# A change to a kernel

A Trainium2 kernel in Tile. Each change is traced through the code before it is run; then its result is given, and at the end why.

## The inputs

From the reference program:

~~~python
D_MODEL = 1024
BATCH = 1
SEQ = 256
DEPTH = 1
M_HEADS = 4
M_HEAD_DIM = D_MODEL // (2 * M_HEADS)
M_CHUNK = 64
CONV_W = 4
A_HEADS = 8
A_KV_GROUPS = 2
A_HPG = A_HEADS // A_KV_GROUPS
A_HEAD_DIM = D_MODEL // (2 * A_HEADS)
CMP_BLOCK = 32
CMP_STRIDE = 16
SEL_BLOCK = 64
SEL_TOP_N = 16
WINDOW = 512
Q_BLOCK = 128
FORCED_BONUS = 1e3
NUM_BUCKETS = 32
MAX_DISTANCE = 128
N_EXPERTS = 32
TOP_K = 4
D_EXPERT = D_MODEL
SWIGLU_LIMIT = 7.0
SWIGLU_ALPHA = 1.702
EXPERT_ROWS = 128
EPS = 1e-6
D_MIX = M_HEADS * M_HEAD_DIM + A_HEADS * A_HEAD_DIM
SPLIT_SIZES = (
    M_HEADS * M_HEAD_DIM,
    M_HEADS * M_HEAD_DIM,
    M_HEADS * M_HEAD_DIM,
    M_HEADS * M_HEAD_DIM,
    M_HEADS,
    M_HEADS,
    A_HEADS * A_HEAD_DIM,
    A_KV_GROUPS * A_HEAD_DIM,
    A_KV_GROUPS * A_HEAD_DIM,
    A_KV_GROUPS * A_HEAD_DIM,
    A_KV_GROUPS * A_HEAD_DIM,
    A_KV_GROUPS * A_HEAD_DIM,
    A_KV_GROUPS * A_HEAD_DIM,
    A_HEADS * 3,
)
D_IN = sum(SPLIT_SIZES)
DEPTH_2 = 2
def setup_inputs(seed=0):
    out = dict(first_inputs(seed))
    for name, value in second_inputs(seed + 1).items():
        if name != "x":
            out[name + "_2"] = value
    return out
def setup_inputs(seed=0):
    import zlib
    import numpy as np
    out = dict(_drawn_inputs(seed))
    spreads = {}
    factors = {'g_post_ffn': 3.16,
     'pos_cmp_k': 8.0,
     'b_router': 3.717,
     'b_up': 8.0,
     'b_down': 8.0,
     'q_norm_g_2': 8.0,
     'k_norm_g_2': 7.055,
     'lambda_q1_2': 3.279,
     'subln_g_2': 4.251,
     'b_rg_2': 8.0,
     'b_ig_2': 8.0,
     'rec_norm_g_2': 3.858,
     'norm_ffn_g_2': 3.72}
    for name, (base, spread) in spreads.items():
        noise = np.random.default_rng([zlib.crc32(name.encode()), seed]).standard_normal(out[name].shape)
        drawn = base * np.exp(spread * noise) if base else spread * noise
        out[name] = __import__('jax').numpy.asarray(drawn.astype(out[name].dtype))
    for name, factor in factors.items():
        out[name] = (out[name] * factor).astype(out[name].dtype)
    return out
~~~

## The kernel

This version passes the check below. Parts that the changes do not touch are left out, as marked.

~~~python
import math
from contextlib import ExitStack
import numpy as np
import concourse.bass as bass
import concourse.tile as tile
from concourse import mybir
F32 = mybir.dt.float32
F32R = mybir.dt.float32r
BF16 = mybir.dt.bfloat16
I32 = mybir.dt.int32
AF = mybir.ActivationFunctionType
ALU = mybir.AluOpType
AX = mybir.AxisListType
PSUM = bass.MemoryType.PSUM
DRAM = bass.MemoryType.DRAM
P = 128
T1 = 256
D = 1024
KT = 8
NE = 32
EPS = 1e-6
NEG = -1.0e30
NMETA = 16
T2 = T1 + NMETA
DFF = 2816
NW = 4
NWX = 1
# ... lines 28 to 38 stand in the diff
CO = {}
_o = 0
for _n, _w in COLS:
    CO[_n] = (_o, _w)
    _o += _w
NCOL = _o
CONST = [("cos", T2), ("sin", T2), ("rot", 128)]
KO = {}
_o = 0
for _n, _w in CONST:
    KO[_n] = (_o, _w)
    _o += _w
NCONST = _o
def _bucket(n):
    n = np.maximum(n, 0)
    nf = np.maximum(n, 1).astype(np.float32)
    large = 16 + (np.log(nf / np.float32(16)) / np.float32(math.log(128 / 16)) * np.float32(16)).astype(np.int32)
    large = np.minimum(large, 31)
    return np.where(n < 16, n, large)
def _shape_constants():
    k = np.zeros((P, NCONST), np.float32)
    def put(name, a):
        o, w = KO[name]
        k[: a.shape[0], o : o + w] = a
    inv = np.float32(500000.0) ** (-np.arange(0, 16, 2, dtype=np.float32) / np.float32(16))
    ang = np.arange(T2, dtype=np.float32)[:, None] * inv[None, :]
    cos = np.ones((P, T2), np.float32)
    sin = np.zeros((P, T2), np.float32)
    rot = np.zeros((P, P), np.float32)
# ... lines 68 to 75 left out
    put("cos", cos)
    put("sin", sin)
    put("rot", rot)
# ... lines 79 to 84 left out
def _tiles(w, n):
    kk, cc = w.shape[0] // P, w.shape[1] // P
    return _lay(w.reshape(kk, P, cc // n, n, P).transpose(2, 1, 3, 0, 4).reshape(cc // n, P, n * kk * P))
def _col(v):
    return v.reshape(-1, P).T
def host_layout(i):
    i = {k: np.asarray(v) for k, v in i.items()}
    o = {}
    x = i["x"][0]
    o["x"] = _lay(x.reshape(2, P, D).transpose(1, 0, 2))
    o["xT"] = _lay(x.T.reshape(KT, P, T1).transpose(1, 0, 2))
    o["kc"] = _shape_constants()
    cols = np.zeros((P, NCOL), np.float32)
# ... lines 98 to 104 stand in the diff
    put("g_pre_mix", _col(i["g_pre_mix"][0]))
    put("conv", i["conv_qk"][0].reshape(4, 8, P).transpose(2, 1, 0).reshape(P, 32))
    put("bi", i["b_gates"][0][:4, None])
    put("bf", i["b_gates"][0][4:, None])
    put("posk", i["pos_cmp_k"][0].reshape(16, P).T)
    put("posv", i["pos_cmp_v"][0].reshape(16, P).T)
    for l in range(2):
        put("norm_mix", _col(i["norm_mix_g_2"][l]), 8 * l)
        put("norm_ffn", _col(i["norm_ffn_g_2"][l]), 8 * l)
        put("qg", np.concatenate([i["q_norm_g_2"][l]] * 2)[:, None], l)
        put("kg", np.concatenate([i["k_norm_g_2"][l]] * 2)[:, None], l)
        put("subg", i["subln_g_2"][l][:, None], l)
        put("conv2", i["conv_w_2"][l].reshape(4, 4, P).transpose(2, 1, 0).reshape(P, 16), 16 * l)
        put("conv2b", _col(i["conv_b_2"][l]), 4 * l)
        put("brg", _col(i["b_rg_2"][l]), 4 * l)
        put("big", _col(i["b_ig_2"][l]), 4 * l)
        put("lru", _col(i["lru_L_2"][l]), 4 * l)
        put("recg", _col(i["rec_norm_g_2"][l]), 4 * l)
        for n, nm in enumerate(("lambda_q1_2", "lambda_k1_2", "lambda_q2_2", "lambda_k2_2")):
            put("lam", i[nm][l][:, None], 4 * l + n)
# ... lines 125 to 131 left out
    ig = np.concatenate([w[:, 2048:2052], np.zeros((D, 28), np.float32), w[:, 2052:2056]], 1)
# ... lines 133 to 136 left out
    oh = np.zeros((32, 384), np.float32)
    oh[_bucket(255 - np.arange(256)), np.arange(256)] = 1.0
    o["relb"] = np.concatenate([oh, i["rel_bias"]], 1)
    o["grow"] = _lay(np.concatenate([i["g_post_mix"], i["g_pre_ffn"], i["g_post_ffn"]], 0))
# ... lines 141 to 144 left out
    wup = i["w_up"][0].reshape(NE, 2, 4, P, 2, 1024).transpose(0, 4, 1, 3, 2, 5).reshape(NE, 4, P, 4096)
    wdn = i["w_down"][0].reshape(NE, 2, 4, P, 1024).transpose(0, 1, 3, 2, 4).reshape(NE, 2, P, 4096)
# ... lines 147 to 154 left out
    for l in range(2):
# ... lines 156 to 159 left out
        gu.append(_tiles(np.concatenate(parts, 1), 4))
# ... lines 161 to 165 left out
class Kernel:
# ... lines 167 to 170 left out
    def ps(self, name, w=512):
        return self.pp.tile([P, 512], F32, name=name, tag="ps")
    def rsqrt(self, pool, x, shape, name):
# ... lines 174 to 178 left out
        for _ in range(3):
# ... lines 180 to 198 left out
    def col(self, name, i=0, n=None):
        o, w = CO[name]
        return self.cols[:, o + i : o + i + (1 if n is None else n)]
    def build(self):
        tc, nc, d = self.tc, self.nc, self.d
        with ExitStack() as st:
# ... lines 205 to 212 left out
            with ExitStack() as s1:
                self.wx = s1.enter_context(tc.tile_pool(name="wx", bufs=NWX, side="right"))
                self.pb1 = s1.enter_context(tc.tile_pool(name="b1", bufs=1, side="right"))
# ... lines 216 to 220 left out
                with tc.tile_pool(name="post", bufs=1, reuse_waits="tile") as pm:
                    self.after_moe(pm)
            self.block2()
    def constants(self):
        nc, d, kp = self.nc, self.d, self.kp
        self.hT2 = kp.tile([P, KT, T2], F32, name="hT2")
        self.xT = self.hT2[:, :, 0:T1]
        nc.sync.dma_start(self.xT, d["xT"])
        self.cols = kp.tile([P, NCOL], F32, name="cols")
        nc.scalar.dma_start(self.cols, d["cols"])
        self.relb = self.pc.tile([32, 392], F32, name="relb")
        nc.gpsimd.dma_start(self.relb, d["relb"])
        self.bada = self.pb1.tile([12, 512], F32, name="bada")
        nc.scalar.dma_start(self.bada, d["bada"])
        self.ident = kp.tile([P, P], F32, name="ident")
        nc.gpsimd.memset(self.ident, 0.0)
        nc.gpsimd.affine_select(self.ident, self.ident, pattern=[[-1, P]], compare_op=ALU.not_equal,
# ... lines 238 to 244 stand in the diff
        done = i = 0
        for it in items:
            if callable(it):
                it()
                continue
            while done < min(len(prods), i + 1 + lead):
                src, _, eng = prods[done]
                src = src()
                n = src.shape[-1]
                hi = ph.tile([P, 128 * nk], F32R, name=f"wh{self.npc}", tag="whi")
                lo = ph.tile([P, 128 * nk], F32R, name=f"wl{self.npc}", tag="wlo")
                self.npc += 1
                self.split(hi[:, :n], lo[:, :n], src, eng)
                parts[done] = (hi, lo)
# ... lines 259 to 261 left out
    def lin_f(self, key, off, nk, xs, then, eng=None, m=P, step=8):
        nc = self.nc
        S = {}
        def prod(k0, k1):
            def f(hi, lo):
                if k0 == 0:
                    S["po"] = self.ps(f"ps_lin{self.nlin}")
                    self.nlin += 1
                po = S["po"]
                xh, xl = xs()
                nn = xh[0].shape[-1]
                for k in range(k0, k1):
                    a = slice((k - k0) * m, (k - k0) * m + m)
                    nc.tensor.matmul(po[:m, :nn], hi[:, a], xh[k], start=(k == 0), stop=False)
                    nc.tensor.matmul(po[:m, :nn], hi[:, a], xl[k], start=False, stop=False)
                    nc.tensor.matmul(po[:m, :nn], lo[:, a], xh[k], start=False, stop=(k == nk - 1))
# ... lines 278 to 282 left out
    def lin_t(self, key, off, n, xs, then, eng=None, order=tuple(range(KT))):
        nc = self.nc
        S = {}
        def prod(k0):
            first, last = k0 == order[0], k0 == order[-1]
            def f(hi, lo):
                if first:
                    S["po"] = [self.ps(f"ps_lin{self.nlin}_{tt}") for tt in range(2)]
                    self.nlin += 1
                xh, xl = xs()
                for tt in range(2):
                    po = S["po"][tt][:, :n]
                    t = slice(tt * P, tt * P + P)
                    nc.tensor.matmul(po, xh[k0][:, t], hi[:, :n], start=first, stop=False)
                    nc.tensor.matmul(po, xh[k0][:, t], lo[:, :n], start=False, stop=False)
                    nc.tensor.matmul(po, xl[k0][:, t], hi[:, :n], start=False, stop=last)
# ... lines 299 to 301 left out
        return [((lambda k0=k0: self.ld[key][:, off + k0 * n : off + k0 * n + n]), prod(k0), eng) for k0 in order]
    def mixer(self):
        tc, nc, d = self.tc, self.nc, self.d
        sa, sx = ExitStack(), ExitStack()
        pa = self.pa = sa.enter_context(tc.tile_pool(name="pa", bufs=1))
        self.pr = sa.enter_context(tc.tile_pool(name="prt", bufs=1))
        sm = ExitStack()
        self.pc = sm.enter_context(tc.tile_pool(name="pmod", bufs=1))
# ... lines 310 to 314 left out
        for nm, n in (("win", 0), ("win", 1), ("wcmp", None), ("wada", 4), ("win", 2), ("win", 3), ("wada", 5), ("wada", 6),
                      ("wint", 1), ("wada", 7), ("wint", 0), ("wada", 8), ("wada", 9), ("wada", 10), ("wada", 11),
                      ("wout", 0), ("wout", 1)):
            ld[nm, n] = self.load_w(d[nm] if n is None else d[nm][n], f"{nm}{n}")
        t8 = lambda nm, tag, dt: self.pb1.tile([P, KT, T1], dt, name=nm, tag=tag)
# ... lines 320 to 322 left out
        self.wr = self.pr.tile([P, KT, NE], F32, name="wr")
        nc.gpsimd.dma_start(self.wr.rearrange("p a b -> p (a b)"), d["wr"])
        self.br = self.pr.tile([P, NE], F32, name="br")
        nc.gpsimd.dma_start(self.br, d["br"].to_broadcast([P, NE]))
        self.modulate(self.pc)
        sm.close()
        ph = sa.enter_context(tc.tile_pool(name="wsplit1", bufs=LEAD1 + 1, reuse_waits="tile"))
# ... lines 330 to 334 left out
    def modulate(self, pc):
        tc, nc, d, pa = self.tc, self.nc, self.d, self.pa
        xT, bt = self.xT, self.bt
        sel = self.selm = pa.tile([P, 12], F32, name="selm")
        nc.gpsimd.memset(sel, 0.0)
        for j in range(4):
            nc.gpsimd.affine_select(sel, sel, pattern=[[-1, 12]], compare_op=ALU.not_equal, fill=1.0, base=-32 * j,
# ... lines 342 to 344 left out
        th = pc.tile([P, 8], F32, name="th")
        nc.scalar.activation(th, self.col("c", 0, 8), AF.Tanh, scale=0.5)
        nc.vector.tensor_scalar(th, th, 0.5, 0.5, op0=ALU.mult, op1=ALU.add)
        nc.vector.tensor_tensor(sc[:, 31:287:32], th, self.col("c", 0, 8), op=ALU.mult)
        pss = self.ps("ps_ss")
        for k in range(KT):
            sq = pc.tile([P, T1], F32, name=f"sq{k}", tag="sq", bufs=2)
            nc.scalar.activation(sq, xT[:, k], AF.Square)
            nc.tensor.matmul(pss[:, :T1], self.ones, sq, start=(k == 0), stop=(k == KT - 1))
        pt = self.ps("ps_tb")
        nc.tensor.matmul(pt[:8, :384], self.relb[:, 384:392], self.relb[:, 0:384], start=True, stop=True)
        strip = pc.tile([8, 384], F32, name="strip")
        nc.vector.tensor_copy(strip, pt[:8, :384])
# ... lines 358 to 365 left out
        nc.gpsimd.affine_select(flip, flip, pattern=[[1, P]], compare_op=ALU.not_equal,
                                fill=1.0, base=-(P - 1), channel_multiplier=1)
# ... lines 368 to 372 left out
        rb = self.rstd(pc, pss[:, :T1], [P, T1], D, "rx")
        nc.vector.tensor_tensor(xT, xT, rb.unsqueeze(1).to_broadcast([P, KT, T1]), op=ALU.mult)
        modc = pc.tile([P, 16], F32, name="modc")
        a1 = pc.tile([P, 8], F32, name="a1")
        for n in (0, 2, 1, 3):
            pm = self.ps(f"ps_mod{n}")
            self.mod_part(pm, n, 0, True, True)
            part = pc.tile([P, 512], F32, name=f"part{n}", tag="part", bufs=2)
            nc.scalar.copy(part, pm)
# ... lines 382 to 389 left out
            q = slice(4 * (n - 2), 4 * (n - 2) + 4)
            m = modc[:, 8 * (n - 2) : 8 * (n - 2) + 8]
            nc.vector.tensor_copy(m, pmc[:, 0:8])
            nc.vector.scalar_tensor_tensor(a1[:, q], m[:, 4:8], 1.0, self.col("g_pre_mix", 4 * (n - 2), 4),
# ... lines 394 to 399 left out
        def flips():
            for q in range(4):
# ... lines 402 to 404 left out
                nc.scalar.copy(bt[:, 2 * q : 2 * q + 2, :].rearrange("p a b -> p (a b)"), pf)
        self.flips = flips
        self.dbg("hT", xT)
    def mod_part(self, pm, n, row, first, last):
        nc = self.nc
        w = self.ld["wada", n]
        for k in range(KT):
            j = k % 4
            o = 31 + 32 * k - row
            nc.tensor.matmul(pm[32 * j : 32 * j + 32, :], self.sc[:, o : o + 32], w[:, k * 512 : k * 512 + 512],
                             start=(first and k < 4), stop=False)
        if last:
            b = self.ident[0:12, n : n + 32] if row == 0 else self.ident[0:12, 0:32]
            for j in range(4):
                c = slice(j * P, j * P + P)
                nc.tensor.matmul(pm[32 * j : 32 * j + 32, c], b, self.bada[:, c], start=False, stop=True)
    def mixer_items(self, sx):
# ... lines 422 to 424 left out
        t = lambda nm, shape, dt=F32: pa.tile(shape, dt, name=nm)
        tx = lambda nm, shape, tag=None, bufs=1: px.tile(shape, F32, name=nm, tag=tag or nm, bufs=bufs)
        xs = lambda: ([self.hhi[:, k] for k in range(KT)], [self.hlo[:, k] for k in range(KT)])
        mneg = tx("mneg", [P, 384])
        nc.gpsimd.memset(mneg, 0.0)
        for a, b in ((0, 128), (256, 384)):
            nc.gpsimd.affine_select(mneg[:, a:b], mneg[:, a:b], pattern=[[1, P]], compare_op=ALU.is_ge,
                                    fill=NEG, base=0, channel_multiplier=-1)
# ... lines 433 to 451 left out
            nc.vector.tensor_scalar(fv, fv, self.col("bf")[0:4], None, op0=ALU.add)
# ... lines 453 to 459 left out
            nc.vector.scalar_tensor_tensor(av, po[0:4], self.col("bi")[0:4], fc, op0=ALU.add, op1=ALU.subtract)
# ... lines 461 to 491 left out
        def compress(n):
            def f():
                w = ld["wcmp", None]
                pc = self.ps(f"ps_cmp{n}")
# ... lines 496 to 514 left out
        def values_c2():
# ... lines 516 to 519 left out
            nc.gpsimd.affine_select(vblk, vblk, pattern=[[-16, 8], [0, 64]], compare_op=ALU.is_ge, fill=0.0,
                                    base=0, channel_multiplier=1)
            nc.gpsimd.affine_select(vblk, vblk, pattern=[[16, 8], [0, 64]], compare_op=ALU.is_ge, fill=0.0,
                                    base=15, channel_multiplier=-1)
# ... lines 524 to 585 left out
        def turn(h):
            def f():
                e = B["e", h]
                pr = B["pr", h] = tx(f"pr{h}", [P, 2, 384], "pr", 2)
                for b in range(2):
                    pt = self.ps(f"ps_t{h}{b}")
# ... lines 592 to 686 left out
                    B["pm"] = self.ps("ps_modr")
                self.mod_part(B["pm"], n, n, n == 4, n == 11)
            return f
        def rows():
            pm = B["pms"] = self.pr.tile([P, 512], F32, name="pms", tag="pms")
# ... lines 692 to 701 left out
            nc.vector.scalar_tensor_tensor(a, m[:, 8:16], 1.0, self.col("g_pre_ffn", 0, 8), op0=ALU.add, op1=ALU.mult)
            self.wr2 = self.pr.tile([P, KT, NE], F32, name="wr2")
            nc.vector.tensor_tensor(self.wr2, self.wr, a.unsqueeze(2).to_broadcast([P, KT, NE]), op=ALU.mult)
        def rows2():
            pc = self.ps("ps_rc")
            for k in range(KT):
                nc.tensor.matmul(pc[:, 0:NE], B["modc2"][:, k : k + 1].to_broadcast([P, P]), self.wr[:, k],
                                 start=(k == 0), stop=(k == KT - 1))
            nc.vector.tensor_tensor(self.br, pc[:, 0:NE], self.br, op=ALU.add)
        def row2(n):
            def f():
                pm = self.ps(f"ps_row{n}")
                nc.tensor.matmul(pm, self.selm[:, n : n + 1].to_broadcast([P, P]), B["pms"], start=True, stop=True)
                hs = slice((n % 2) * 512, (n % 2) * 512 + 512)
                if n < 6:
                    nc.vector.tensor_tensor(self.g1[:, hs], pm, grow[n], op=ALU.mult)
                elif n < 8:
                    nc.scalar.copy(self.s2r[:, hs], pm)
                elif n < 10:
                    nc.vector.scalar_tensor_tensor(self.a2[:, hs], pm, 1.0, grow[n], op0=ALU.add, op1=ALU.mult)
                else:
                    nc.vector.tensor_tensor(self.g2[:, hs], pm, grow[n], op=ALU.mult)
            return f
        def turn_cat(k):
            def f():
                pt = self.ps(f"ps_ct{k}")
                for tt in range(2):
                    nc.tensor.transpose(pt[:, tt * P : tt * P + P], cat[:, tt, k * P : k * P + P], self.ident)
# ... lines 730 to 732 left out
                self.split(self.yhi[:, k], self.ylo[:, k], pt[:, :T1])
            return f
        self.py = []
        ys = lambda: ([self.yhi[:, k] for k in range(KT)], [self.ylo[:, k] for k in range(KT)])
        def end_att():
# ... lines 738 to 740 left out
            self.pb2 = self.sw2.enter_context(tc.tile_pool(name="b1b", bufs=1, side="right", reuse_waits="tile"))
            self.g2 = self.pb2.tile([P, D], F32, name="g2")
            self.bias_parts()
            self.w01 = [self.next_w(c, f"we_{i}") for i, c in enumerate(chunks)]
# ... lines 745 to 747 left out
        def F(key, n, then):
            a, b = self.lin_f(key, n * 1024, KT, xs, then, None, P, 4)
            return [a, b[:2] + (pool,)]
        def T(key, off, n, xs, then, order=tuple(range(KT))):
            return [p if i % 2 else p[:2] + (pool,) for i, p in enumerate(self.lin_t(key, off, n, xs, then, None, order))]
        def show():
            for nm, ap in (("vm", vm), ("so", so), ("kk", kk), ("qa", qa), ("vs", vs), ("mr", mr), ("acol", acol), ("qk", qk)):
                self.dbg(nm, ap)
        W0, W1, W2, W3 = (("win", n) for n in range(4))
        so_, vm_ = T(("wint", 1), 0, 512, xs, oin), T(("wint", 0), 0, 512, xs, vin)
        O = [T(("wout", n), 0, 512, ys, self.py.append, (4, 5, 6, 7, 0, 1, 2, 3)) for n in range(2)]
        it = self.lin_f("wins", 2240, KT, xs, gates, None, 36) + F(W0, 2, cin(0)) + F(W0, 3, cin(1))
        it += T("wins", 0, 280, xs, values) + [self.flips] + F(W0, 0, keys(0)) + F(W0, 1, keys(1)) + [gates2, compress(1), values_c]
# ... lines 761 to 768 left out
        it += [row1(11), mixed(2), turn_cat(6), turn_cat(7), rows, mixed(3), end_att, bias(0), rows2]
# ... lines 770 to 773 left out
    def close_mixer(self):
# ... lines 775 to 785 left out
        for tt in range(2):
            for n in range(2):
                hs = slice(n * 512, n * 512 + 512)
# ... lines 789 to 794 left out
        for tt in range(2):
            for k0 in range(0, KT, 4):
                pt = self.ps(f"ps_h{tt}{k0}")
                for k in range(4):
                    nc.tensor.transpose(pt[:, k * P : k * P + P], x[:, tt, (k0 + k) * P : (k0 + k) * P + P], self.ident)
                (nc.scalar.copy if k0 else nc.vector.tensor_copy)(
                    x1T[:, k0 : k0 + 4, tt * P : tt * P + P], pt.rearrange("p (a b) -> p a b", a=4))
            for k in range(KT):
                nc.tensor.matmul(pl[:, tt * NE : tt * NE + NE], x1T[:, k, tt * P : tt * P + P], self.wr2[:, k],
                                 start=(k == 0), stop=(k == KT - 1))
        r2 = self.rstd(pr, sv[:, 2:4], [P, 2], D, "rz")
        self.lg = pr.tile([P, 2, NE], F32, name="lgr")
        for tt in range(2):
            nc.vector.scalar_tensor_tensor(self.lg[:, tt], pl[:, tt * NE : tt * NE + NE], r2[:, tt : tt + 1], self.br,
# ... lines 809 to 811 left out
        for tt in range(2):
# ... lines 813 to 816 left out
    def router(self):
        tc, nc, d = self.tc, self.nc, self.d
        lg = self.lg
        W = [P, 2, NE]
        t = lambda nm, shape=W: self.pr.tile(shape, F32, name=nm)
        sel, eq, ce, t8, ng = t("sel"), t("eq"), t("ce"), t("t8", [P, 2, 8]), t("ng", [P, 2, 2])
        self.gate = gate = self.pb1.tile(W, F32, name="gate")
        self.slot = slot = self.pb1.tile(W, F32, name="slot")
        for tt in range(2):
            nc.vector.max(t8[:, tt], lg[:, tt])
        v4 = t8[:, :, 3:4].to_broadcast(W)
        nc.vector.tensor_tensor(sel, lg, v4, op=ALU.is_gt)
        nc.vector.tensor_tensor(gate, lg, t8[:, :, 0:1].to_broadcast(W), op=ALU.subtract)
        nc.scalar.activation(gate, gate, AF.Exp)
        nc.vector.tensor_tensor(eq, lg, v4, op=ALU.is_equal)
        nc.vector.tensor_reduce(ng[:, :, 0:1], sel, axis=AX.X, op=ALU.add)
        nc.vector.tensor_scalar(ng[:, :, 0:1], ng[:, :, 0:1], -1.0, 4.0, op0=ALU.mult, op1=ALU.add)
        for tt in range(2):
            nc.vector.tensor_tensor_scan(ce[:, tt], self.ones[:, 0:NE], eq[:, tt], 0.0, op0=ALU.mult, op1=ALU.add)
        nc.vector.tensor_tensor(ce, ce, ng[:, :, 0:1].to_broadcast(W), op=ALU.is_le)
        nc.vector.tensor_tensor(ce, ce, eq, op=ALU.mult)
        nc.vector.tensor_tensor(sel, sel, ce, op=ALU.add)
        below = t("below", [P, P])
        nc.gpsimd.memset(below, 1.0)
        nc.gpsimd.affine_select(below, below, pattern=[[1, P]], compare_op=ALU.is_gt, fill=0.0,
                                base=0, channel_multiplier=-1)
        pr = self.ps("ps_rank")
        nc.tensor.matmul(pr[:, 0:NE], below, sel[:, 0], start=True, stop=True)
        nc.tensor.matmul(pr[:, NE : 2 * NE], self.ones, sel[:, 0], start=True, stop=False)
        nc.tensor.matmul(pr[:, NE : 2 * NE], below, sel[:, 1], start=False, stop=True)
        nc.vector.tensor_tensor(gate, gate, sel, op=ALU.mult)
        nc.vector.tensor_reduce(ng[:, :, 1:2], gate, axis=AX.X, op=ALU.add)
        nc.vector.reciprocal(ng[:, :, 1:2], ng[:, :, 1:2])
        nc.vector.tensor_tensor(gate, gate, ng[:, :, 1:2].to_broadcast(W), op=ALU.mult)
        nc.vector.scalar_tensor_tensor(slot, pr[:, 0 : 2 * NE].rearrange("p (a b) -> p a b", a=2), 1.0, sel,
                                       op0=ALU.add, op1=ALU.mult)
        nc.vector.tensor_scalar(slot, slot, -1.0, None, op0=ALU.add)
        self.sel = self.pb1.tile(W, F32, name="selk")
        nc.gpsimd.tensor_copy(self.sel, sel)
        self.dbg("gate", gate)
        self.dbg("slot", slot)
    def sort_experts(self, px):
        nc, pb, sel = self.nc, self.pb1, self.sel
        pc = self.ps("ps_cnt")
        for tt in range(2):
            nc.tensor.matmul(pc[0:32, 0:1], sel[:, tt], self.ones[:, 0:1], start=(tt == 0), stop=(tt == 1))
        for tt in range(2):
            nc.tensor.matmul(pc[0:32, 2:34], self.ones[:, 0:32], sel[:, tt], start=(tt == 0), stop=(tt == 1))
        t = lambda nm, w=32: px.tile([32, w], F32, name=nm)
        cnt, key, row, gr, eq, rank, ev = t("s_cnt", 1), t("s_key", 1), t("s_row"), t("s_gr"), t("s_eq"), t("s_rank", 1), t("s_ev", 1)
# ... lines 867 to 872 left out
        nc.gpsimd.affine_select(lt, lt, pattern=[[-1, 32]], compare_op=ALU.is_gt, fill=0.0, base=0, channel_multiplier=1)
        nc.vector.tensor_tensor(gr, first[:, 0:32], self.ident[0:32, 0:32], op=ALU.mult)
        nc.vector.tensor_reduce(first[:, 32:33], gr, axis=AX.X, op=ALU.add)
        nc.vector.tensor_tensor(gr, self.iotas[0:32, 0:32], self.ident[0:32, 0:32], op=ALU.mult)
        nc.vector.tensor_reduce(ev, gr, axis=AX.X, op=ALU.add)
        nc.vector.tensor_copy(cnt, pc[0:32, 0:1])
        nc.vector.tensor_tensor(key, cnt, first[:, 32:33], op=ALU.add)
        nc.vector.tensor_tensor(row, pc[0:32, 2:34], first[:, 0:32], op=ALU.add)
        nc.vector.tensor_scalar(gr, row, key, None, op0=ALU.is_gt)
        nc.vector.scalar_tensor_tensor(eq, row, key, lt, op0=ALU.is_equal, op1=ALU.mult)
        nc.vector.tensor_tensor(gr, gr, eq, op=ALU.add)
        nc.vector.tensor_reduce(rank, gr, axis=AX.X, op=ALU.add)
        perm = t("s_perm")
        nc.vector.tensor_scalar(perm, self.iotas[0:32, 0:32], rank, None, op0=ALU.is_equal)
        po = self.ps("ps_ord")
        nc.tensor.matmul(po[0:1, 0:32], ev, perm, start=True, stop=True)
        nc.tensor.matmul(po[0:1, 32:64], cnt, perm, start=True, stop=True)
        self.eord = pb.tile([1, NE], I32, name="eord")
        nc.vector.tensor_copy(self.eord, po[0:1, 0:32])
# ... lines 892 to 897 stand in the diff
        self.rem = pb.tile([1, NE + 1], I32, name="rem")
        nc.vector.tensor_copy(self.rem, rem)
        ptr = self.ps("ps_sgT")
        src = (self.slot, self.gate)
        for i in range(2):
            for tt in range(2):
                nc.tensor.transpose(ptr[0:32, i * T1 + tt * P : i * T1 + tt * P + P], src[i][:, tt], self.ident)
        sg = px.tile([P, 2 * T1], F32, name="s_sg", tag="y", bufs=2)[0:32]
        nc.scalar.copy(sg, ptr[0:32, :])
        pso = self.ps("ps_sgo")
        for i in range(2):
            for tt in range(2):
                nc.tensor.matmul(pso[:, (2 * i + tt) * 32 : (2 * i + tt) * 32 + 32],
                                 sg[:, i * T1 + tt * P : i * T1 + tt * P + P], perm, start=True, stop=True)
        self.sslot = pb.tile([P, 2, NE], F32, name="sslot")
        self.sgate = pb.tile([P, 2, NE], F32, name="sgate")
        nc.vector.tensor_copy(self.sslot.rearrange("p a b -> p (a b)"), pso[:, 0:64])
        nc.vector.tensor_copy(self.sgate.rearrange("p a b -> p (a b)"), pso[:, 64:128])
        r3 = px.tile([32, 3, 32], F32, name="s_r3")
        nc.vector.tensor_copy(r3, self.ident[0:32, 0:32].unsqueeze(1).to_broadcast([32, 3, 32]))
        p3 = self.ps("ps_p3")
        nc.tensor.matmul(p3[0:96, 0:32], r3.rearrange("p a b -> p (a b)"), perm, start=True, stop=True)
        self.perm3 = pb.tile([96, NE], BF16, name="perm3")
        nc.vector.tensor_copy(self.perm3, p3[0:96, 0:32])
    def next_w(self, src, name, second=False):
# ... lines 923 to 927 left out
        elif second or i >= NW2 + NW + NWX:
# ... lines 929 to 933 left out
    def bias_parts(self):
        nc, d = self.nc, self.d
        self.bpart = self.pb2.tile([96, 3072], BF16, name="bpart")
# ... lines 937 to 939 left out
        for q in range(3):
            nc.gpsimd.affine_select(e3, e3, pattern=[[-1, 2]], compare_op=ALU.not_equal, fill=1.0, base=-32 * q,
                                    channel_multiplier=1)
        nc.gpsimd.tensor_copy(self.e3, e3)
    def bias_part(self, c):
        def f():
            nc = self.nc
            b = self.pr.tile([96, 512], F32, name=f"bx{c}", tag="bx", bufs=2)
            o = self.bpart[:, c * 512 : c * 512 + 512]
            nc.scalar.dma_start(b, self.d["bexp"][:, c * 512 : c * 512 + 512])
            nc.scalar.copy(o, b)
            nc.vector.tensor_tensor(b, b, o, op=ALU.subtract)
            for q in (32, 64):
                r = slice(q, q + 32)
                nc.scalar.copy(o[r], b[r])
            r = slice(64, 96)
            nc.vector.tensor_tensor(b[r], b[r], o[r], op=ALU.subtract)
            nc.scalar.copy(o[r], b[r])
        return f
    def expert_chunks(self, r):
        d = self.d
        out = []
        for c in range(6):
            src = d["wexp"][r, c] if isinstance(r, int) else d["wexp"][bass.ds(r, 1), c].rearrange("a p f -> (a p) f")
            out.append(src)
# ... lines 965 to 978 stand in the diff
            self.acc = self.hT2.rearrange("p a b -> p (a b)")[:, 0 : 2 * D].rearrange("p (a b) -> p a b", a=2)
            nc.gpsimd.memset(self.acc, 0.0)
            col01 = [(self.slot[:, :, r : r + 1], self.gate[:, :, r : r + 1], self.e3[:, r : r + 1]) for r in range(2)]
            for r in order:
                if r == 0:
                    w = self.w01
                elif r == 1:
                    src = self.expert_chunks(1)
                    w = [self.next_w(src[c], f"we1_{c}") for c in range(6)]
                else:
# ... lines 989 to 1011 stand in the diff
            self.wx = None
            self.load2(0)
            with tc.If(nc.values_load(self.rem[0:1, NE : NE + 1], min_val=-T1, max_val=T1) > 0):
                self.overflow()
    def overflow(self):
        tc, nc, pm = self.tc, self.nc, self.pm
# ... lines 1018 to 1026 stand in the diff
                        src = self.expert_chunks(e)
                        w = [self.next_w(src[c], f"wo{lo}_{b}_{c}", True) for c in range(6)]
                        nc.vector.tensor_copy(cslot, self.sslot[:, :, bass.ds(r, 1)])
                        nc.vector.tensor_copy(cgate, self.sgate[:, :, bass.ds(r, 1)])
                        nc.vector.tensor_copy(cperm, self.perm3[:, bass.ds(r, 1)])
                        xg = self.gather([(cslot,)], float(cap + 64 * b), 64, f"o{lo}_{b}")
                        self.expert((cslot, cgate, cperm), float(cap + 64 * b), 64, w, xg, f"o{lo}_{b}")
    def gather(self, cols, base, m, tag):
        nc, pm = self.nc, self.pm
        n = m * len(cols)
        oh = pm.tile([P, 2, n], F32, name=f"oh{tag}", tag="oh", bufs=2)
        for i, c in enumerate(cols):
            for tt in range(2):
# ... lines 1040 to 1046 stand in the diff
                for tt in range(2):
                    nc.tensor.matmul(pg[:, (k - k0) * n : (k - k0) * n + n], self.h2[:, tt, k * P : k * P + P], oh[:, tt],
                                     start=(tt == 0), stop=(tt == 1))
            q = min(KT, k0 + per) - k0
            nc.scalar.copy(xg[:, k0 : k0 + q].rearrange("p a b -> p (a b)"), pg[:, : q * n])
        return xg
# ... lines 1053 to 1084 stand in the diff
            nc.vector.tensor_scalar(gl[i], pu[i], 7.0, 0.5, op0=ALU.min, op1=ALU.mult)
# ... lines 1086 to 1115 stand in the diff
        self.xhi = p2.tile([P, KT, T2], F32R, name="xhi")
        self.xlo = p2.tile([P, KT, T2], F32R, name="xlo")
        x, acc, hT = self.x, self.acc, self.hT2
        nc.scalar.copy(self.xhi[:, :, 0:NMETA], self.metan)
        nc.vector.tensor_tensor(self.xlo[:, :, 0:NMETA], self.metan, self.xhi[:, :, 0:NMETA].bitcast(F32), op=ALU.subtract)
        xn = []
        for tt in range(2):
            ss = pm.tile([P, 2], F32, name=f"ssm{tt}", tag="ssm", bufs=2)
            jk = pm.tile([P, D], F32, name=f"jkm{tt}", tag="xg", bufs=2)
            nc.scalar.activation(jk, acc[:, tt], AF.Square, accum_out=ss[:, 0:1])
            r = self.rstd(pm, ss[:, 0:1], [P, 1], D, f"rm{tt}")
            nc.vector.scalar_tensor_tensor(jk, acc[:, tt], r, self.g2, op0=ALU.mult, op1=ALU.mult)
            nc.vector.tensor_tensor(x[:, tt], x[:, tt], jk, op=ALU.add)
            nc.scalar.activation(jk, x[:, tt], AF.Square, accum_out=ss[:, 1:2])
            r = self.rstd(pm, ss[:, 1:2], [P, 1], D, f"rn{tt}")
            nc.vector.tensor_scalar(jk, x[:, tt], r, None, op0=ALU.mult)
            xn.append(jk)
        self.dbg("x2", x)
        g = self.col("norm_mix", 0, 8)
        for k in range(KT):
            pt = self.ps(f"ps_xn{k}")
            for tt in range(2):
                nc.tensor.transpose(pt[:, tt * P : tt * P + P], xn[tt][:, k * P : k * P + P], self.ident)
            hi, lo = self.xhi[:, k, NMETA:], self.xlo[:, k, NMETA:]
            nc.scalar.activation(hi, pt[:, :T1], AF.Copy, scale=g[:, k : k + 1])
            nc.vector.scalar_tensor_tensor(lo, pt[:, :T1], g[:, k : k + 1], hi.bitcast(F32), op0=ALU.mult, op1=ALU.subtract)
        for k in range(0, KT, 2):
            pt = self.ps(f"ps_x2{k}")
            for i in range(2):
                for tt in range(2):
                    nc.tensor.transpose(pt[:, i * T1 + tt * P : i * T1 + tt * P + P],
                                        x[:, tt, (k + i) * P : (k + i) * P + P], self.ident)
            nc.scalar.copy(hT[:, k : k + 2, NMETA:], pt.rearrange("p (a b) -> p a b", a=2))
# ... lines 1149 to 1159 left out
    def split(self, hi, lo, src, eng=None):
        nc = self.nc
        nc.scalar.copy(hi, src)
        (eng or nc.vector).tensor_tensor(lo, src, hi.bitcast(F32), op=ALU.subtract)
    def col_rstd(self, pool, acc, n, num, name):
        nc = self.nc
        q = n // 4
        pc = self.ps(name + "c")
        for j in range(4):
            nc.tensor.matmul(pc[0:q, j : j + 1], acc[:, j * q : j * q + q], self.ones[:, 0:1], start=True, stop=True)
        r = self.rstd(pool, pc[0:q, 0:4], [q, 4], num, name)
        pr = self.ps(name + "r")
        for j in range(4):
            nc.tensor.matmul(pr[:, j * q : j * q + q], r[:, j : j + 1].to_broadcast([q, P]), self.ident[0:q, 0:q],
                             start=True, stop=True)
        return pr[:, :n]
    def sum_sq(self, pool, k, t0, name):
        nc = self.nc
        n = T2 - t0
        src = self.hT2[:, k, t0:]
        if k == 0:
            self.ssum = pool.tile([P, T2], F32, name=f"{name}sum", tag="ssum", bufs=1)
# ... lines 1182 to 1186 left out
    def norm_h(self, pool, g, t0, name):
        nc = self.nc
        n = T2 - t0
        r = self.col_rstd(pool, self.ssum[:, :n], n, D, name)
        for k in range(KT):
            t = pool.tile([P, T2], F32, name=f"{name}x{k}", tag="nsq", bufs=2)
            nc.vector.scalar_tensor_tensor(t[:, :n], self.hT2[:, k, t0:], g[:, k : k + 1], r, op0=ALU.mult, op1=ALU.mult)
            self.split(self.xhi[:, k, :n], self.xlo[:, k, :n], t[:, :n], nc.gpsimd if k % 3 == 1 else nc.vector)
    def xparts(self, t0, n):
        return lambda: ([self.xhi[:, k, t0 : t0 + n] for k in range(KT)], [self.xlo[:, k, t0 : t0 + n] for k in range(KT)])
    def block2(self):
        tc, nc, d = self.tc, self.nc, self.d
        with ExitStack() as s:
            self.ph = s.enter_context(tc.tile_pool(name="wsplit", bufs=LEAD + 1, reuse_waits="tile"))
# ... lines 1201 to 1205 left out
            for tt in range(2):
                for c in range(2):
                    ot = self.ph.tile([P, 1024], F32R, name=f"ot{tt}{c}", tag="whi").bitcast(F32)[:, 0:512]
                    pt = self.ps(f"ps_out{tt}{c}")
                    for k in range(4):
                        nc.tensor.transpose(pt[:, k * P : k * P + P],
                                            hT[:, 4 * c + k, NMETA + tt * P : NMETA + tt * P + P], self.ident)
                    nc.scalar.copy(ot, pt)
                    nc.sync.dma_start(self.out[tt * P : tt * P + P, c * 512 : c * 512 + 512], ot)
    def consts2(self, p2):
# ... lines 1216 to 1225 left out
        for o, w, off in ((0, T2, 144), (T2, 144, 16)):
            nc.gpsimd.affine_select(m2[:, o : o + w], m2[:, o : o + w], pattern=[[-1, w]], compare_op=ALU.is_ge,
                                    fill=NEG, base=off, channel_multiplier=1)
        self.ma = ma = p2.tile([16, 16], F32, name="ma")
        nc.gpsimd.memset(ma, 0.0)
        nc.gpsimd.affine_select(ma, ma, pattern=[[-1, 16]], compare_op=ALU.is_ge, fill=NEG, base=0, channel_multiplier=1)
# ... lines 1232 to 1237 left out
        lc = self.col("lam", 0, 8).rearrange("p (a b) -> p a b", b=2)
# ... lines 1239 to 1245 left out
        for l in range(2):
# ... lines 1247 to 1249 left out
            nc.vector.tensor_scalar(self.subg[:, l : l + 1], self.col("subg", l), 1.0 - li, None, op0=ALU.mult)
        self.qgs = p2.tile([P, 2], F32, name="qgs")
        nc.vector.tensor_scalar(self.qgs, self.col("qg", 0, 2), 0.125, None, op0=ALU.mult)
        self.hbias = []
        for nm in ("brg", "big"):
            t = p2.tile([P, 8], F32, name="h" + nm)
            nc.vector.tensor_scalar(t, self.col(nm, 0, 8), 0.5, None, op0=ALU.mult)
            self.hbias.append(t)
        L = self.col("lru", 0, 8)
        t8 = lambda nm: p2.tile([P, 8], F32, name=nm)
        ab, e, s, s2, acc = t8("la"), t8("le8"), t8("ls"), t8("ls2"), t8("lacc")
# ... lines 1261 to 1266 left out
        nc.vector.memset(acc, 1.0 / 15.0)
        for c in (13, 11, 9, 7, 5, 3, 1):
            nc.vector.tensor_tensor(acc, acc, s2, op=ALU.mult)
            nc.vector.tensor_scalar(acc, acc, 1.0 / c, None, op0=ALU.add)
        nc.vector.tensor_tensor(acc, acc, s, op=ALU.mult)
        nc.vector.tensor_scalar(ab, L, -1.0, 0.0, op0=ALU.mult, op1=ALU.max)
        self.hla = p2.tile([P, 8], F32, name="hla")
        nc.vector.scalar_tensor_tensor(self.hla, acc, 2.0, ab, op0=ALU.mult, op1=ALU.add)
# ... lines 1275 to 1279 left out
        pm = self.ps("ps_meta")
        for k in range(KT):
            nc.tensor.matmul(pm[:, 0:NMETA], self.ones, self.metan[:, k], start=(k == 0), stop=(k == KT - 1))
        r = self.rstd(p2, pm[:, 0:NMETA], [P, NMETA], D, "rmeta")
        for k in range(KT):
            nc.vector.scalar_tensor_tensor(self.metan[:, k], self.metaT[:, k], self.col("norm_mix", k), r,
                                           op0=ALU.mult, op1=ALU.mult)
    def layer2(self, l):
        tc, nc, d = self.tc, self.nc, self.d
        hT = self.hT2
        t0 = NMETA * l
        nq = T2 - t0
        st = ExitStack()
        B = {}
        def tile_(nm, shape, dt=F32, tag=None, bufs=1):
            return B["px"].tile(shape, dt, name=f"{nm}_{l}", tag=tag or nm, bufs=bufs)
        def part(nm, k):
            key = (nm, k // 4)
            if key not in B:
                tag = {("yhi", 0): "rr", ("yhi", 1): "ii", ("ylo", 0): "xc", ("ylo", 1): "gl"}[key]
                B[key] = tile_(f"{nm}{k // 4}", [P, 4, T2], F32R, tag)
            return B[key][:, k % 4]
        def begin():
            B["px"] = st.enter_context(tc.tile_pool(name=f"mix{l}", bufs=1, reuse_waits="tile"))
            for nm in ("ry", "rt"):
# ... lines 1305 to 1311 left out
        def conv(n):
# ... lines 1313 to 1423 left out
        def vtr(n):
            def f():
                v, vt = B["v", n], B["vt"]
                pt = self.ps(f"ps_v{l}{n}")
# ... lines 1428 to 1481 left out
        def turn(h):
            def f():
                a, ea = B["e", h][:, 0], B["ea", h]
                pt = self.ps(f"ps_pt{l}{h}")
# ... lines 1486 to 1493 left out
                at = B["at", h] = tile_(f"at{h}", [P, 384], tag="at2", bufs=2)
# ... lines 1495 to 1498 left out
        def value(h):
            def f():
                at, ax, vt = B["at", h], B["ax", h], B["vt"]
# ... lines 1502 to 1589 left out
~~~

## The check

Each version is built for the chip and then run in the instruction-level simulator with its race detector on. The run must end, and the outputs must be finite and agree with the reference within bounds. A version can fail by a data race, a semaphore race, a deadlock, NaN or inf, wrong values, a read of memory that it has not written, or a refusal by the build. The simulator fills memory that was never written with NaN and refuses most reads of bytes that still belong to an earlier tile. Tile gives a tile its slot at its first write; tiles of one tag take their slots in the order in which the code first writes them, while other ready work may be reordered; a deadlock over slots is found when the kernel is built.

## Change 1, to the kernel above

~~~diff
--- before.py
+++ after.py
@@ -28,11 +28,12 @@
 NW2 = 1
 NW3 = 1
 NHEAVY = 4
+NSMALL = 12
 LEAD = 4
 LEAD1 = 3
 NFF = DFF // P
 COLS = [
-    ("iota", 128), ("iotas", 128), ("c", 8), ("g_pre_mix", 8), ("g_pre_ffn", 8), ("conv", 32), ("bi", 1), ("bf", 1), ("posk", 16), ("posv", 16),
+    ("iotas", 128), ("c", 8), ("g_pre_mix", 8), ("g_pre_ffn", 8), ("conv", 32), ("bi", 1), ("bf", 1), ("posk", 16), ("posv", 16),
     ("norm_mix", 16), ("qg", 2), ("kg", 2), ("subg", 2), ("conv2", 32), ("conv2b", 8),
     ("brg", 8), ("big", 8), ("lru", 8), ("recg", 8), ("norm_ffn", 16), ("lam", 8),
 ]
@@ -98,7 +99,6 @@
     def put(name, a, sub=0):
         s, w = CO[name]
         cols[: a.shape[0], s + sub : s + sub + a.shape[1]] = a
-    put("iota", np.tile(np.arange(64, dtype=np.float32), 2)[None].repeat(P, 0))
     put("iotas", np.arange(P, dtype=np.float32)[None].repeat(P, 0))
     put("c", _col(i["c"][0]))
     put("g_pre_ffn", _col(i["g_pre_ffn"][0]))
@@ -238,7 +238,7 @@
                                 fill=1.0, base=0, channel_multiplier=1)
         self.ones = kp.tile([P, P], F32, name="ones")
         nc.vector.memset(self.ones, 1.0)
-        self.iota, self.iotas = self.col("iota", 0, P), self.col("iotas", 0, P)
+        self.iotas = self.col("iotas", 0, P)
     def run(self, items, ph, lead, nk):
         prods = [it for it in items if not callable(it)]
         parts = {}
@@ -892,6 +892,7 @@
         cap = px.tile([1, NE], F32, name="s_cap")
         nc.gpsimd.memset(cap, 64.0)
         nc.gpsimd.memset(cap[:, 2 : 2 + NHEAVY], 128.0)
+        nc.gpsimd.memset(cap[:, NE - NSMALL :], 32.0)
         rem = px.tile([1, NE + 1], F32, name="s_rem")
         nc.vector.tensor_tensor(rem[:, 0:NE], po[0:1, 32:64], cap, op=ALU.subtract)
         nc.vector.tensor_reduce(rem[:, NE:], rem[:, 0:NE], axis=AX.X, op=ALU.max)
@@ -965,14 +966,16 @@
         return out
     def moe(self):
         tc, nc = self.tc, self.nc
+        slots = [64, 64] + [128] * NHEAVY + [64] * (NE - 2 - NHEAVY - NSMALL) + [32] * NSMALL
         heavy = list(range(2, 2 + NHEAVY))
-        light = list(range(2 + NHEAVY, NE))
+        light = [list(range(2 + NHEAVY, NE - NSMALL)), list(range(NE - NSMALL, NE))]
         order = [0, 1]
         n = NHEAVY + 1
         for i in range(n):
-            order += light[len(light) * i // n : len(light) * (i + 1) // n]
+            for g in light:
+                order += g[len(g) * i // n : len(g) * (i + 1) // n]
             order += heavy[i : i + 1]
-        lights = [r for r in order if r not in heavy]
+        ahead = {}
         with ExitStack() as s:
             self.wp3 = s.enter_context(tc.tile_pool(name="w3", bufs=NW3, side="right", reuse_waits="tile"))
             pm = self.pm = s.enter_context(tc.tile_pool(name="moe", bufs=1, side="right", reuse_waits="tile"))
@@ -989,23 +992,21 @@
                     reg = nc.sync.value_load(self.eord[0:1, r : r + 1], min_val=0, max_val=NE - 1)
                     src = self.expert_chunks(reg)
                     w = [self.next_w(src[c], f"we{r}_{c}") for c in range(6)]
-                n = 128 if r in heavy else 64
+                n = slots[r]
                 if r < 2:
                     col = col01[r]
                     if r == 0:
                         x01 = self.gather(col01, 0.0, 64, "01")
                         self.sort_experts(pm)
                     xg = x01[:, :, r * 64 : r * 64 + 64]
-                elif n == 128:
-                    col = (self.sslot[:, :, r : r + 1], self.sgate[:, :, r : r + 1], self.perm3[:, r : r + 1])
-                    xg = self.gather([col], 0.0, 128, f"{r}")
                 else:
                     col = (self.sslot[:, :, r : r + 1], self.sgate[:, :, r : r + 1], self.perm3[:, r : r + 1])
-                    i = lights.index(r) - 2
-                    if i % 4 == 0:
-                        g4 = lights[i + 2 : i + 6]
-                        xg4 = self.gather([(self.sslot[:, :, q : q + 1],) for q in g4], 0.0, 64, f"{r}")
-                    xg = xg4[:, :, (i % 4) * 64 : (i % 4) * 64 + 64]
+                    if r not in ahead:
+                        g = [q for q in order[order.index(r) :] if slots[q] == n and q >= 2][: {128: 1, 64: 4, 32: 6}[n]]
+                        xs = self.gather([(self.sslot[:, :, q : q + 1],) for q in g], 0.0, n, f"{r}")
+                        for i, q in enumerate(g):
+                            ahead[q] = xs[:, :, i * n : i * n + n]
+                    xg = ahead[r]
                 self.expert(col, 0.0, n, w, xg, f"{r}")
                 if r == 0:
                     self.consts2(self.kp)
@@ -1018,9 +1019,9 @@
         cslot = pm.tile([P, 2, 1], F32, name="o_slot")
         cgate = pm.tile([P, 2, 1], F32, name="o_gate")
         cperm = pm.tile([96, 1], BF16, name="o_perm")
-        for lo, hi, cap in ((0, 2, 64), (2, 2 + NHEAVY, 128), (2 + NHEAVY, NE, 64)):
+        for lo, hi, cap in ((0, 2, 64), (2, 2 + NHEAVY, 128), (2 + NHEAVY, NE - NSMALL, 64), (NE - NSMALL, NE, 32)):
             with tc.For_i(lo, hi, 1) as r:
-                for b in range((T1 - cap) // 64):
+                for b in range(-(-(T1 - cap) // 64)):
                     rem = nc.values_load(self.rem[0:1, bass.ds(r, 1)], min_val=-T1, max_val=T1)
                     with tc.If(rem > 64 * b):
                         e = nc.sync.value_load(self.eord[0:1, bass.ds(r, 1)], min_val=0, max_val=NE - 1)
@@ -1040,7 +1041,7 @@
                 nc.vector.tensor_scalar(oh[:, tt, i * m : i * m + m], self.iotas[:, 0:m], base, c[0][:, tt],
                                         op0=ALU.add, op1=ALU.is_equal)
         xg = pm.tile([P, KT, n], F32, name=f"xg{tag}", tag="xg", bufs=2)
-        per = 512 // n
+        per = 512 // n if 512 % n == 0 else 2
         for k0 in range(0, KT, per):
             pg = self.ps(f"ps_g{tag}_{k0}")
             for k in range(k0, min(KT, k0 + per)):
@@ -1053,32 +1054,34 @@
     def expert(self, col, base, m, w, xg, tag):
         nc, pm = self.nc, self.pm
         slot, gate, perm = col
-        two = m == 64
-        nb = 1 if two else 2
-        t = lambda nm, bufs=2: [pm.tile([P, 512], F32, name=f"{nm}{tag}_{i}", tag=nm, bufs=bufs) for i in range(nb)]
+        q = P // m
+        nb = 2 if q == 1 else 1
+        wd = min(512, 1024 // q)
+        t = lambda nm, bufs=2: [pm.tile([P, 512], F32, name=f"{nm}{tag}_{i}", tag=nm, bufs=bufs)[:, :wd] for i in range(nb)]
         sel = perm.to_broadcast([96, m])
         pg = pm.tile([P, 2, P], F32, name=f"pg{tag}", tag="pg", bufs=2)
-        io = self.iota if two else self.iotas
+        io = self.iotas[:, 0:m].unsqueeze(1).to_broadcast([P, q, m])
         for tt in range(2):
-            nc.vector.tensor_scalar(pg[:, tt], io, base, slot[:, tt], op0=ALU.add, op1=ALU.is_equal)
+            o = pg[:, tt].rearrange("p (a b) -> p a b", b=m)
+            nc.vector.tensor_scalar(o, io, base, slot[:, tt], op0=ALU.add, op1=ALU.is_equal)
             nc.vector.tensor_scalar(pg[:, tt], pg[:, tt], gate[:, tt], None, op0=ALU.mult)
         ppg = self.ps(f"ps_pg{tag}")
         for tt in range(2):
             nc.tensor.transpose(ppg[:, tt * P : tt * P + P], pg[:, tt], self.ident)
         gt = pm.tile([P, T1], F32, name=f"gt{tag}", tag="gt", bufs=2)
         nc.scalar.copy(gt, ppg[:, :T1])
-        half = (slice(0, 64), slice(64, 128))
+        rows = [slice(i * m, i * m + m) for i in range(q)]
         def product(lhs, ws, boff, name):
             po = [self.ps(f"{name}{i}") for i in range(nb)]
-            dst = [po[0][half[0], :], po[0][half[1], :]] if two else [po[0], po[1]]
+            dst = [po[0][r, :wd] for r in rows] if q > 1 else po
             for k in range(KT):
-                for s in range(2):
-                    o = (k % 4) * 1024 + s * 512
-                    nc.tensor.matmul(dst[s], lhs(k), ws[k // 4][:, o : o + 512], start=(k == 0), stop=False)
-            for s in range(2):
-                o = boff + s * 512
-                nc.tensor.matmul(dst[s], sel, self.bpart[:, o : o + 512], start=False, stop=True)
-            return po
+                for s in range(len(dst)):
+                    o = (k % 4) * 1024 + s * wd
+                    nc.tensor.matmul(dst[s], lhs(k), ws[k // 4][:, o : o + wd], start=(k == 0), stop=False)
+            for s in range(len(dst)):
+                o = boff + s * wd
+                nc.tensor.matmul(dst[s], sel, self.bpart[:, o : o + wd], start=False, stop=True)
+            return [p[:, :wd] for p in po]
         pu = product(lambda k: xg[:, k], w[0:2], 0, f"ps_u{tag}")
         gl, sg, li, at = t("gl"), t("sg", 3), t("li"), t("at")
         for i in range(nb):
@@ -1086,30 +1089,32 @@
             nc.scalar.activation(sg[i], gl[i], AF.Tanh, scale=1.702)
             nc.vector.scalar_tensor_tensor(sg[i], sg[i], 1.0, gl[i], op0=ALU.add, op1=ALU.mult)
         pl = product(lambda k: xg[:, k], w[2:4], 1024, f"ps_l{tag}")
+        nt = wd // P
         for i in range(nb):
             nc.vector.tensor_scalar(li[i], pl[i], 7.0, -7.0, op0=ALU.min, op1=ALU.max)
             nc.vector.scalar_tensor_tensor(li[i], li[i], 1.0, sg[i], op0=ALU.add, op1=ALU.mult)
             pt = self.ps(f"ps_at{tag}{i}")
-            for c in range(4):
+            for c in range(nt):
                 nc.tensor.transpose(pt[:, c * P : c * P + P], li[i][:, c * P : c * P + P], self.ident)
-            nc.scalar.copy(at[i], pt)
-        if two:
-            lhs = lambda k: at[0][:, (k % 4) * P + 64 * (k // 4) : (k % 4) * P + 64 * (k // 4) + 64]
+            nc.scalar.copy(at[i], pt[:, :wd])
+        if q == 1:
+            lhs = lambda k: at[k // 4][:, (k % 4) * P : (k % 4) * P + P]
         else:
-            lhs = lambda k: at[k // 4][:, (k % 4) * P : (k % 4) * P + P]
+            lhs = lambda k: at[0][:, (k % nt) * P + m * (k // nt) : (k % nt) * P + m * (k // nt) + m]
         py = product(lhs, w[4:6], 2048, f"ps_d{tag}")
         y = t("y")
         for i in range(nb):
             nc.scalar.copy(y[i], py[i])
-        for tt in range(2):
-            for s in range(2):
-                pc = self.ps(f"ps_c{tag}{tt}{s}")
-                if two:
-                    nc.tensor.matmul(pc, gt[half[s], tt * P : tt * P + P], y[0][half[s], :], start=True, stop=True)
-                else:
-                    nc.tensor.matmul(pc, gt[:, tt * P : tt * P + P], y[s], start=True, stop=True)
-                a = self.acc[:, tt, s * 512 : s * 512 + 512]
-                nc.vector.tensor_tensor(a, a, pc, op=ALU.add)
+        per = 512 // wd
+        for s in range(1024 // wd):
+            yr = y[0][rows[s], :] if q > 1 else y[s]
+            gr = gt[rows[s]] if q > 1 else gt
+            for t0 in range(0, 2, per):
+                pc = self.ps(f"ps_c{tag}{t0}{s}")
+                for tt in range(t0, t0 + per):
+                    nc.tensor.matmul(pc[:, (tt - t0) * wd : (tt - t0) * wd + wd], gr[:, tt * P : tt * P + P], yr, start=True, stop=True)
+                a = self.acc[:, t0 : t0 + per, s * wd : s * wd + wd]
+                nc.vector.tensor_tensor(a, a, pc.rearrange("p (a b) -> p a b", a=per), op=ALU.add)
     def after_moe(self, pm):
         nc, p2 = self.nc, self.p2
         self.dbg("y2", self.acc)
~~~

### Trace

1. Diff by hunk.
 - Constants: `NSMALL = 12` is added and the `iota` column (128 wide) leaves `COLS`.
 - Host: the `put("iota", ...)` goes.
 - `constants`: `self.iota` goes.
 - `sort_experts`: a third gpsimd `memset` on `cap[:, 20:32]`, value 32.
 - `moe`: `slots`, `light` in two lists, a new `order`, and `ahead` in place of `lights`/`xg4`. This alters the lifetimes of tag "xg".
 - `overflow`: a fourth range with cap 32 and a rounded-up trip count.
 - `gather`: `per` for widths that do not divide 512.
 - `expert`: general `q = P // m`, `wd`, row slices, PSUM slices, and the combine.

2. Removed name. Does anything printed still use `self.iota`? The only reader was `io = self.iota if two else self.iotas`, now `self.iotas[:, 0:m].unsqueeze(1).to_broadcast([P, q, m])`. `COLS` offsets are recomputed by the `CO` loop, so host and kernel agree. For m=64 the broadcast repeats 0..63 twice, the values of the old column; for m=32, 0..31 four times. The output view `rearrange("p (a b) -> p a b", b=m)` has the matching [128, q, m] shape.

3. Capacities. `slots` has 2+4+14+12 = 32 entries. `cap` becomes 64,64, 128 at 2..5, 64 at 6..19, 32 at 20..31, matching `slots`. The three memsets overlap in one tile on one engine, and Tile tracks that write-after-write. In `overflow`, `-(-(T1 - cap) // 64)` gives 3, 2, 3, and for cap 32: -224//64 = -4, hence 4 trips. Bases 32, 96, 160, 224 with m=64 cover slots 32..287, so every slot up to 255 is reached. The guard `rem > 64 * b` uses count minus 32. Consistent.

4. Expert with m=32: q=4, nb=1, wd=256. `dst` is four slices at partitions 0, 32, 64, 96 of one bank, 256 columns each. Could one slice's `start=True` wipe another's sum? The Trainium skill's PSUM page gives the zero region as the bank times the 32-partition quadrants written, and each slice has its own quadrant, so the accumulations stay apart. `mod_part` already writes `pm[32 * j : 32 * j + 32, :]` up to partition 96.

5. Columns. Weight offset `(k % 4) * 1024 + s * 256` for s=0..3 covers 1024. After the transpose nt=2, so feature tile k sits in row block k//2, column block k%2; `lhs` reads `(k % 2) * 128 + 32 * (k // 2)`. For k=0 that is 0..31, for k=3 160..191, for k=7 224..255, inside wd=256. Correct. For m=64, nt=4 gives back the old formula.

6. Combine, m=32: per=2, `t0` is 0 only, and two matmuls fill columns 0..255 and 256..511 of one `pc`, each `start=True, stop=True`. The second clears bits and not data, and nothing accumulates afterwards, so this holds. Operands `gt[rows[s]]` and `y[0][rows[s], :]` share start partitions 0/32/64/96, which the TensorE page allows as row tiles. Could different row tiles collide in a bank? Each s has its own "ps" tile and both matmuls in it use one row tile. `a` is [128, 2, 256] against `pc.rearrange(..., a=2)`. For wd=512, per=1, shapes [128, 1, 512]. These agree.

7. Gather widths: 4×64=256 gives per=2; 6×32=192 gives per=2, 384 columns in a bank; the last 64-group has two entries, 128, per=4. Largest "xg" tile is still 8×256 floats, so the slot size does not grow.

8. Order by hand. The 14-list is cut at 0,2,5,8,11,14 and the 12-list at 0,2,4,7,9,12. Order: 0,1, 6,7, 20,21, 2, 8,9,10, 22,23, 3, ... ending 29,30,31. All 32 appear once.

9. Live "xg" tiles, since `tag="xg", bufs=2` is unchanged context. At r=0, `x01` takes one slot, last read by expert 1. At r=6, g=[6,7,8,9] takes the second. At r=20, g=[20,21,22,23,24,25] takes the slot of `x01` after expert 1. At r=2, `slots[2]` is 128, so `gather` makes a third tile. The tile for 6..9 is still to be read by experts 8 and 9, and the tile for 20..25 by 22..25. All those reads follow expert 2 in the code. No slot is free.

10. Can reordering let experts 8 and 9 run first? Expert 2's `product` needs `xg`, so its `ps_u2` cannot be written. Expert 8's `ps_pg8` and `ps_u8` have the same tag "ps" and are first written after expert 2's "ps" tiles; its "gl", "sg", "li" tiles queue likewise behind expert 2's. So expert 8 waits for expert 2, expert 2 for its `xg`, and that slot for expert 9 or 25. The cycle closes.

11. Did the old order avoid this? There the lights formed one group of four at a time: at heavy 2 after expert 10, group 6..9 was finished and only 10..13 was live, so one group plus one heavy fitted two slots. The second light group is what brings a third.

12. Ranking. Arithmetic, PSUM regions and operand shapes trace correctly. The third live "xg" tile at r=2 does not depend on data or timing, and the slot cycle is met when the kernel is built, before any value is computed. The remaining doubt is a builder objection to the new operand forms at partition 96, which no printed line supports. The forecast is a deadlock over the two "xg" slots.

Verdict before the run: it deadlocks (chance of passing: 4 in 100).

### Result

The version deadlocked.

~~~text
DeadlockException: Deadlock detected!
Tile we8_1_3617 (needed by I-3618, InstDMACopy from kernel.py::933) is waiting for a slot of tag 'w' of pool 'w' (bufs=4); all of that tag's slots are held by we2_0_3454, we2_1_3456, we2_3_3460, we2_4_3462.
Tile xg2_3469 (needed by I-3479, InstTensorCopy from kernel.py::1052) is waiting for a slot of tag 'xg' of pool 'moe' (bufs=2); all of that tag's slots are held by xg20_3095, xg6_2823.
Tile pg10_3895 (needed by I-3896, InstTensorScalarPtr from kernel.py::1066) is waiting for a slot of tag 'pg' of pool 'moe' (bufs=2); all of that tag's slots are held by pg8_3627, pg9_3744.
Tile oh26_5216 (needed by I-5217, InstTensorScalarPtr from kernel.py::1041) is waiting for a slot of tag 'oh' of pool 'moe' (bufs=2); all of that tag's slots are held by oh10_3861, oh3_4358.
If the tiles on a line above must be live at the same time, raise bufs= for their tag or give some of them another tag.
  line 1591, in kernel: with tile.TileContext(nc, schedule_with_timeline_sim=True) as tc:
~~~

## Trying a fix

Steps 9 and 10 found it: `xg2_3469` waits while `xg20_3095` and `xg6_2823` hold both "xg" slots; the w, pg and oh lines follow from that. Each width needs its own slot. Groups of four 32-row experts keep the total at 8 + 4 + 4 KiB.

~~~diff
--- before.py
+++ after.py
@@ -1003,5 +1003,5 @@
                     col = (self.sslot[:, :, r : r + 1], self.sgate[:, :, r : r + 1], self.perm3[:, r : r + 1])
                     if r not in ahead:
-                        g = [q for q in order[order.index(r) :] if slots[q] == n and q >= 2][: {128: 1, 64: 4, 32: 6}[n]]
+                        g = [q for q in order[order.index(r) :] if slots[q] == n and q >= 2][: {128: 1, 64: 4, 32: 4}[n]]
                         xs = self.gather([(self.sslot[:, :, q : q + 1],) for q in g], 0.0, n, f"{r}")
                         for i, q in enumerate(g):
@@ -1041,5 +1041,5 @@
                 nc.vector.tensor_scalar(oh[:, tt, i * m : i * m + m], self.iotas[:, 0:m], base, c[0][:, tt],
                                         op0=ALU.add, op1=ALU.is_equal)
-        xg = pm.tile([P, KT, n], F32, name=f"xg{tag}", tag="xg", bufs=2)
+        xg = pm.tile([P, KT, n], F32, name=f"xg{tag}", tag=f"xg{m}", bufs=1)
         per = 512 // n if 512 % n == 0 else 2
         for k0 in range(0, KT, per):
~~~

One group of each width is live at a time, and a width's next gather stands after its previous group's last reader, so one slot per width closes no cycle. The three tags take 16 KiB per partition, as the two old slots did. `x01` and the overflow tiles fit the 64-row tag. What remains is a fault that the deadlock hid, chiefly a refusal of matmul operands starting at partition 96. Chance of passing: 77 in 100.

The patched version passed the check.

The run confirms in the simulator, not on a chip, that the patch as a whole cures the deadlock. Tags and group size ran together, so neither is proven alone. "Each width needs its own slot" is too strong: as to slots alone, `bufs=3` would also hold the three tiles, but for more space than the other pools leave here. The patch gives up the groups of six and the second slot within a width; `else 2` in `per` is left unused.

## Why change 1 failed

The rule, from the code and the message, is that tiles of one tag that must be live together may not outnumber its slots when each waits for a reader that itself waits for the new tile. A group's tile stays live until its last expert has read its slice of `ahead`. Before the change one light group was live at a time, which left the second slot for a heavy expert.

On a chip. The build stops while the instructions are being ordered, so no program exists and nothing reaches a chip.

The trace in hindsight. Steps 9 and 10 decided it, and both hold. Step 9 counted the live `xg` tiles at expert 2. Step 10 closed the cycle through the tags "ps", "gl", "sg" and "li"; the message prints a weight tag, a further edge that the trace did not list. Recounted: the order in step 8, the trip counts 3, 2, 3, 4 in step 3, and the widths in step 7. Step 2 rests on the printed readers of `self.iota` only. The patched version keeps the code of `expert`, so its pass settles the operand doubt of step 12 in the simulator. It drops the 192-column gather of step 7, which therefore stays untested. Whether the inputs reached the overflow ranges is not shown.

To carry over. When a change interleaves work whose tiles share a tag, list at each new tile the tiles of that tag still to be read. If they fill `bufs`, ask whether the last readers of all of them wait for the new tile; only then is it a deadlock.
